# A change to a kernel

A Trainium2 kernel in raw Bass. Each change is traced through the code before it is run; then its result is given, and at the end why.

## The inputs

From the reference program:

~~~python
D_MODEL = 1024
BATCH = 1
SEQ = 1024
DEPTH = 1
DEC_BATCH = 8
DEC_SEQ = 8
PAST_LEN = 1024
PAGE_SIZE = 128
H_M = 4
DH_M = D_MODEL // 2 // H_M
W_M = H_M * DH_M
H_S = 8
DH_S = D_MODEL // 2 // H_S
W_S = H_S * DH_S
N_IN = 4 * W_M + 2 * H_M + 3 * W_S
MLSTM_CHUNK = 64
SB_QBLOCK = 128
SB_BIAS_INIT = -7.0
GATE_SOFTCAP = 15.0
PEER_HEADS = 8
PEER_NKEYS = 128
PEER_NEXPERTS = PEER_NKEYS * PEER_NKEYS
PEER_DKEY = 256
PEER_TOPK = 16
PEER_BLOCK = 128
EPS = 1e-6
kernel_name = 'hymba_mlstm_stickbreak_peer_step'
~~~

The reference program's inputs, by name, type and shape:

~~~text
x_prompt: float32 [1, 1024, 1024]
x_sample: float32 [8, 8, 1024]
cache_sb_k: float32 [1, 80, 128, 8, 64]
cache_sb_v: float32 [1, 80, 128, 8, 64]
state_mlstm_C: float32 [1, 8, 4, 128, 128]
state_mlstm_n: float32 [1, 8, 4, 128]
state_mlstm_m: float32 [1, 8, 4]
page_table: int32 [8, 8]
c_prompt: float32 [1, 1024]
c_sample: float32 [8, 1024]
w_ada: float32 [1, 1024, 6144]
b_ada: float32 [1, 6144]
norm_mix_g: float32 [1, 1024]
norm_ffn_g: float32 [1, 1024]
w_in: float32 [1, 1024, 3592]
b_gates: float32 [1, 8]
qnorm_g: float32 [1, 8, 64]
knorm_g: float32 [1, 8, 64]
sb_bias: float32 [1, 8]
mlstm_head_g: float32 [1, 4, 128]
w_out: float32 [1, 1024, 1024]
w_query: float32 [1, 1024, 2048]
sub_keys_a: float32 [1, 128, 128]
sub_keys_b: float32 [1, 128, 128]
expert_u: float32 [1, 16384, 1024]
expert_v: float32 [1, 16384, 1024]
~~~

## The kernel

This version passes the check below. Parts that the changes do not touch are left out, as marked.

~~~python
from contextlib import ExitStack
import numpy as np
import concourse.bass as bass
from concourse import mybir
ALU = mybir.AluOpType
ACT = mybir.ActivationFunctionType
AX = mybir.AxisListType
F32 = mybir.dt.float32
BF16 = mybir.dt.bfloat16
I32 = mybir.dt.int32
U32 = mybir.dt.uint32
ds = bass.ds
P = 128
D = 1024
KD = D // P
SEQ = 1024
NT = SEQ // P
NB = 8
SQ = 8
NS = NB * SQ
PAST = 1024
PAGE = 128
NPG = PAST // PAGE
HM, DM = 4, 128
HS, DS = 8, 64
WM, WS = HM * DM, HS * DS
NIN = 4 * WM + 2 * HM + 3 * WS
TT = SEQ + NS
CAP = 15.0
EPS = 1e-6
HIDE = -1e30
PH, NK, DK, TK = 8, 128, 128, 16
NE = NK * NK
KX = PH * TK
HT = 32
D0, D1 = 4, 8
TD = (D1 - D0) * P
GATHER_TILES = [0, 1, 2, 3, NT]
# ... lines 39 to 44 stand in the diff
FAR = float(2 * NE)
STEPS, SOFT_STEP = 2 * PH + 1 + PH + PH // 2 + 1, 2 * PH + PH
EXP_LN = "natural_log_exp_and_others"
class Signal:
    def __init__(self, sem, per=1, ahead=0):
        self.sem, self.per, self.ahead = sem, per, ahead
    def at(self, k, n=None):
# ... lines 52 to 54 left out
def build(nc, io):
    ctx = ExitStack()
    with ctx:
        scopes = [(ctx, [])]
        def sem(name):
            scope, held = scopes[-1]
            held.append(scope.enter_context(nc.semaphore(name)))
            return held[-1]
        def pool_dma_sem(name):
            return ctx.enter_context(nc.semaphore(name))
# ... lines 65 to 88 left out
        mod_d = dram("mod_d", (1 + NB, 6 * D))
        mix_d = dram("mix_d", ((NT + 1) * P, 4 * WM))
        sq_d = dram("sq_d", ((NT + 1) * P, WS))
        x1_d = dram("x1_d", ((NT + 1) * P, D))
        shared = dict(nc=nc, pool_dma_sem=pool_dma_sem, io=io, sem=sem, signal=signal, reached=reached, prime=prime,
                      mod_d=mod_d, mix_d=mix_d, sq_d=sq_d, x1_d=x1_d)
        outer = ExitStack()
        with outer:
# ... lines 97 to 103 left out
            with nc.sbuf_tensor("w_in_sb", [P, KD, NIN], F32) as w_in_sb:
# ... lines 105 to 107 left out
            with nc.sbuf_tensor("cols", [P, NT + 1, P], F32) as cols, \
                 nc.sbuf_tensor("bm_rows", [HM, TT], F32) as bm_rows, \
                 nc.sbuf_tensor("carry_all", [P, HM, NT + NB], F32) as carry_all, \
                 nc.sbuf_tensor("w_out_sb", [P, KD, D], F32) as w_out:
# ... lines 112 to 114 left out
                with nc.sbuf_tensor("hcat_s", [P, D], F32) as hcat_s, \
                     nc.sbuf_tensor("past_K", [P, 2, NPG, WS], F32) as Kp, \
                     nc.sbuf_tensor("past_V", [P, 2, NPG, WS], F32) as Vp, \
                     nc.sbuf_tensor("past_rows", [P, NB * NPG], I32) as rows:
                    shared.update(hcat_s=hcat_s, Kp=Kp, Vp=Vp, rows=rows, past_v_in=pool_dma_sem("past_v_in"),
                                  past_k_in=[pool_dma_sem(f"past_k_in{n}") for n in range(4)])
                    phase(sample_mlstm, **shared)
                    phase(sample_attention, **shared)
# ... lines 123 to 130 stand in the diff
    NC_, CH = 6 * D // 512, 512
    NBUF = 3
    with ExitStack() as ctx:
        sb = lambda n, s, d=F32: ctx.enter_context(nc.sbuf_tensor(n, s, d))
        ps = lambda n, s, d=F32: ctx.enter_context(nc.psum_tensor(n, s, d))
        R = 1 + NB
# ... lines 137 to 166 left out
        def _(pool):
# ... lines 168 to 171 left out
            for n in range(NC_):
                if n >= 2:
                    pool.wait_ge(mod_added, n - 1)
                bias = io["b_ada"][0:1, n * CH:(n + 1) * CH].broadcast_to([R, CH])
# ... lines 176 to 230 left out
def load_rows(eng, dst, mod_d, col, sample):
    if sample:
        src = mod_d[1:1 + NB, col:col + D].unsqueeze(1).broadcast_to([NB, SQ, D])
    else:
        src = mod_d[0:1, col:col + D].broadcast_to([P, D])
    return eng.dma_start(dst, src)
def projection(nc, io, sem, signal, reached, prime, mod_d, mix_d, sq_d, ident, w_in_sb, w_in_loaded, gate_rows, **_):
    with ExitStack() as ctx:
        sb = lambda n, s, d=F32: ctx.enter_context(nc.sbuf_tensor(n, s, d))
        ps = lambda n, s, d=F32: ctx.enter_context(nc.psum_tensor(n, s, d))
        x = sb("x", [P, D])
        gain, shift = sb("gain", [P, D]), sb("shift", [P, D])
# ... lines 243 to 249 left out
        ssq, ssh = sb("ssq", [P, 1]), sb("ssh", [P, 2, HS])
        rstd, rsh = sb("rstd", [P, 1]), sb("rsh", [P, 2, HS])
# ... lines 252 to 258 left out
        consts_in, mods_in = sem("consts_in"), sem("mods_in")
        x_in, x_free = signal("x_in", 16), signal("x_free", 1, 1)
# ... lines 261 to 264 left out
        gate_a, gate_v, gate_t, gate_c = signal("gate_a", 2), signal("gate_v", 3), signal("gate_t"), signal("gate_c")
# ... lines 266 to 283 left out
            def load(k, sample):
                reached(sp, x_free, x_free.ago(k))
                if sample:
                    load_rows(sp, gain[0:NS, :], mod_d, D, True).then_inc(mods_in, 16)
                    load_rows(sp, shift[0:NS, :], mod_d, 0, True).then_inc(mods_in, 16)
                    sp.wait_ge(mods_in, 64)
                    sp.dma_start(x[0:NS, :], io["x_sample"].rearrange("b q d -> (b q) d")).then_inc(x_in.sem, 16)
                else:
                    sp.dma_start(x[:, :], io["x_prompt"][0, ds(k * P, P), :]).then_inc(x_in.sem, 16)
# ... lines 293 to 452 left out
def gates(nc, io, sem, signal, reached, ident, gate_rows, cols, bm_rows, carry_all, sel_head, **_):
    NCH = NT + NB
    with ExitStack() as ctx:
        sb = lambda n, s, d=F32: ctx.enter_context(nc.sbuf_tensor(n, s, d))
        ps = lambda n, s, d=F32: ctx.enter_context(nc.psum_tensor(n, s, d))
# ... lines 458 to 548 left out
    SLOTS = NT * HS
    with ExitStack() as ctx:
        sb = lambda n, s, d=F32: ctx.enter_context(nc.sbuf_tensor(n, s, d))
        ps = lambda n, s, d=F32: ctx.enter_context(nc.psum_tensor(n, s, d))
        gate_a = sb("gate_a_rows", [P, D])
# ... lines 554 to 556 left out
        after = sb("after", [P, P])
# ... lines 558 to 568 left out
        den, ssq, fac = sb("den", [P, 2, HM]), sb("m_ssq", [P, HM]), sb("fac", [P, HM])
# ... lines 570 to 602 left out
            def load(k):
                if k >= 1:
                    sp.wait_ge(mix_free, k)
                    sp.wait_ge(up_out, k)
                sp.dma_start(mx[:, :, :], mix_d[k * P:(k + 1) * P, :].rearrange("p (j n) -> p j n", j=4)).then_inc(mix_in, 16)
                sp.dma_start(v1[:, :, 0:DM], mix_d[k * P:(k + 1) * P, 2 * WM:3 * WM].rearrange("p (h n) -> p h n", h=HM)).then_inc(mix_in, 16)
# ... lines 609 to 962 left out
    at = bass.IndirectOffsetOnAxis(rows[:, g * 2 * NPG + n:g * 2 * NPG + n + 1], 0)
# ... lines 964 to 967 left out
        sb = lambda n, s, d=F32: ctx.enter_context(nc.sbuf_tensor(n, s, d))
# ... lines 969 to 983 left out
        den, ssq, fac, junk = sb("s_den", [NS, 2, HM]), sb("s_ssq", [NS, HM]), sb("s_fac", [NS, HM]), sb("s_junk", [NS, P])
        table, table_f = sb("s_table", [P, NB * NPG], I32), sb("s_table_f", [P, NB * NPG])
        lane, lane_f = sb("s_lane", [P, 1], I32), sb("s_lane_f", [P, 1])
        table_in, lane_set, rows_set = sem("s_table_in"), sem("s_lane_set"), sem("s_rows_set")
        psQ, psN, psE = ps("s_psQ", [P, 2 * HM, NS]), ps("s_psN", [P, NBH]), ps("s_psE", [P, 512])
# ... lines 989 to 1015 left out
            def keep(a, pattern, base, cm, fill):
                pool.affine_select(out=a, in_=a, compare_op=ALU.is_ge, fill=fill, base=base, pattern=pattern, channel_multiplier=cm)
                pool.drain()
# ... lines 1019 to 1176 left out
        sb = lambda n, s, d=F32: ctx.enter_context(nc.sbuf_tensor(n, s, d))
        ps = lambda n, s, d=F32: ctx.enter_context(nc.psum_tensor(n, s, d))
        gate_a = sb("a_gate", [NS, D])
# ... lines 1180 to 1191 left out
        bias = sb("a_bias", [P, 1])
# ... lines 1193 to 1227 left out
            def keep(a, pattern, base, cm, op=ALU.is_ge, fill=0.0):
                pool.affine_select(out=a, in_=a, compare_op=op, fill=fill, base=base, pattern=pattern, channel_multiplier=cm)
                pool.drain()
# ... lines 1231 to 1458 left out
        sb = lambda n, s, d=F32, new=sb: new(f"{name}_{n}", s, d)
# ... lines 1460 to 1464 left out
        self.found, self.found_i = sb("found", [P, KX]), sb("found_i", [P, KX], I32)
        self.gates, self.gsum = sb("gates", [P, PH, TK]), sb("gsum", [P, PH])
# ... lines 1467 to 1469 left out
def choose(dve, c, scores, scores_in, soft_v, soft_a, nth):
# ... lines 1471 to 1518 left out
    dve.tensor_reduce(c.gsum[:, :], c.gates[:, :, :], AX.X, ALU.add)
    dve.drain()
    dve.reciprocal(c.gsum[:, :], c.gsum[:, :])
    dve.drain()
# ... lines 1523 to 1545 stand in the diff
        ps = lambda n, s, d=F32: ctx.enter_context(nc.psum_tensor(n, s, d))
        ident = sb("r_ident", [P, P])
        hT_g = sb("hT_g", [P, KD, P])
        w_q = sb("w_query_sb", [P, 2, KD, 512])
        sub, sub_rows = sb("sub_keys_T", [P, 2, NK]), sb("sub_keys", [P, 2, NK])
        gain, shift = sb("r_gain", [P, D]), sb("r_shift", [P, D])
        xp, hf = sb("r_x", [P, 2, D]), sb("hf", [P, D])
        qT = sb("qT", [P, 2, 4, P])
        sc, sg = sb("scores", [P, 2, 2 * PH, NK]), sb("scores_g", [P, 2 * PH, NK])
        c = Choice(sb, "r")
        number, number_i = sb("number", [P, NK]), sb("number_i", [P, NK], I32)
        ab = sb("ab", [P, 2, KX])
        ssq, rstd = sb("r_ssq", [P, 1]), sb("r_rstd", [P, 1])
# ... lines 1559 to 1591 stand in the diff
                    sp.wait_ge(q_out, n - 1)
                sp.dma_start(w_q[:, n % 2, :, :], io["w_query"][0, :, n % NG * 512:(n % NG + 1) * 512].rearrange("(k p) n -> p k n", p=P)).then_inc(wq_in[n % 2], 16)
            def keep(d, quarter):
                q = d * (P // HT) + quarter
                sp.wait_ge(g_kept, d * (P // GT) + (quarter + 1) * HT // GT)
                sp.dma_start(G_d[q], gs[:, q % NS_, :, :]).then_inc(g_stored[q % NS_], 16)
            load(0)
            for n, name in enumerate(("sub_keys_a", "sub_keys_b")):
                sp.dma_start(sub_rows[:, n, :], io[name][0]).then_inc(sub_in, 16)
# ... lines 1601 to 1631 stand in the diff
        def _(pool):
            pool.iota(number_i[:, :], [[1, NK]], base=0, channel_multiplier=0)
# ... lines 1634 to 1636 left out
            pool.affine_select(out=ident[:, :], in_=ident[:, :], compare_op=ALU.not_equal, fill=1.0, base=0,
# ... lines 1638 to 1643 stand in the diff
            pe.wait_ge(set_up, 1)
            pe.transpose(psT[:, 0:NK], sub_rows[:, 0, :], ident[:, :])
            pe.transpose(psT[:, NK:2 * NK], sub_rows[:, 1, :], ident[:, :]).then_inc(sub_t, 1)
            pe.wait_ge(sub_c, 1)
            def turn(i):
                pe.wait_ge(h_d, i + 1)
# ... lines 1650 to 1668 left out
            def score(i, g):
                n = NG * i + g
                pe.wait_ge(q_copied, n + 1)
                if n >= 1:
                    pe.wait_ge(sc_copied, n)
                for u in range(4):
# ... lines 1675 to 1681 stand in the diff
                pe.transpose(psT[:, P:2 * P], ab[:, 1, :], ident[:, :])
                pe.transpose(psT[:, 2 * P:3 * P], c.gates[:, :, :].rearrange("p h k -> p (h k)"), ident[:, :]).then_inc(made_t, 1)
            def spread(i):
                pe.wait_ge(oa_set, i + 1)
                pe.wait_ge(ob_set, i + 1)
                if i >= 2:
                    pe.wait_ge(g_kept, i - 1)
                for t in range(GT):
# ... lines 1690 to 1711 stand in the diff
            def norm(i):
                act.wait_ge(ssq_d, i + 1)
                act.activation(rstd[:, :], ssq[:, :], ACT.Ln, scale=1.0 / D, bias=EPS)
                act.drain()
                act.activation(rstd[:, :], rstd[:, :], ACT.Exp, scale=-0.5).then_inc(rstd_d, 1)
            def keep_turned(i, k):
                act.wait_ge(h_t, i + 1)
                if not is_dense(k) and nth_kept[k] >= 1:
                    act.wait_ge(q_out, NG * (before(k) + 1))
                act.activation(turned(k, slice(0, 4)), psT[:, 0:512].rearrange("p (j t) -> p j t", t=P)[:, :, 0:rows(k)], ACT.Copy).then_inc(hT_a, 1)
            def copy_queries(i, g):
                n = NG * i + g
                act.wait_ge(q_out, n + 1)
                if n >= 2:
                    act.wait_ge(sc_out, n - 1)
                act.activation(qT[:, n % 2, :, :], psQ[:, :].rearrange("p (j t) -> p j t", t=P), ACT.Copy).then_inc(q_copied, 1)
# ... lines 1728 to 1737 stand in the diff
                for t in range(GT):
                    m = act.activation(oa[:, i % NO, t, :], oa[:, i % NO, t, :], ACT.Copy, scale=kT[:, d % 2, 2, n * GT + t:n * GT + t + 1])
                m.then_inc(oa_set, 1)
            def keep(i):
                q, t0 = i * GT // HT, i * GT % HT
                act.wait_ge(g_out, i + 1)
# ... lines 1744 to 1761 stand in the diff
                        if 2 <= at < 2 + NG:
# ... lines 1763 to 1770 stand in the diff
            dve.tensor_copy(sub[:, :, :], psT[:, 0:2 * NK].rearrange("p (a n) -> p a n", a=2)).then_inc(sub_c, 1)
# ... lines 1772 to 1790 stand in the diff
                dve.drain()
                dve.tensor_tensor(hf[:, :], hf[:, :], shift[:, :], ALU.add).then_inc(h_d, 1)
                dve.drain()
                dve.sem_inc(x_free, 1)
            def keep_turned(i, k):
                dve.wait_ge(h_t, i + 1)
                if not is_dense(k) and nth_kept[k] >= 1:
                    dve.wait_ge(q_out, NG * (before(k) + 1))
                dve.tensor_copy(turned(k, slice(4, 8)), psT[:, 512:1024].rearrange("p (j t) -> p j t", t=P)[:, :, 0:rows(k)]).then_inc(hT_v, 1)
            def keep_picks(d):
                dve.wait_ge(made_t, d + 1)
                dve.tensor_copy(kT[:, d % 2, :, :], psT[:, 0:3 * P].rearrange("p (j t) -> p j t", t=P)).then_inc(kT_set, 1)
                dve.drain()
            def hot(i, d, n):
# ... lines 1805 to 1813 stand in the diff
                dve.tensor_scalar(ab[:, 0, :], ab[:, 1, :], ROUND, -ROUND, ALU.add, ALU.add)
                dve.drain()
# ... lines 1816 to 1838 stand in the diff
                    next(pieces, None)
# ... lines 1840 to 1857 stand in the diff
    FOLD, RIPE, KEEP, LOAD = PB, 2 * PB, 3 * PB, 4 * PB
    with ExitStack() as ctx:
        sb = lambda n, s, d=F32: ctx.enter_context(nc.sbuf_tensor(n, s, d))
        ps = lambda n, s, d=F32: ctx.enter_context(nc.psum_tensor(n, s, d))
# ... lines 1862 to 1866 left out
        g = sb("e_g", [P, 2, TD // HT, GA, HT])
        W = sb("e_W", [P, NW, TD])
        gate, gate_s = sb("e_gate", [P, D]), sb("e_gate_s", [NS, D])
        x1 = sb("e_x1", [P, D])
# ... lines 1871 to 1877 stand in the diff
        set_up = sem("e_setup")
# ... lines 1879 to 1881 left out
        pu_in, pv_in = [pool_dma_sem(f"pick_u_in{i}") for i in range(NGU)], [pool_dma_sem(f"pick_v_in{i}") for i in range(NGV)]
        xg_in, xr_in, fold_in, y_kept = pool_dma_sem("x_rows_in"), pool_dma_sem("x1_rows_in"), pool_dma_sem("fold_in"), pool_dma_sem("y_rows_kept")
        dotted, acted, spent, y_set = sem("dotted"), sem("acted"), sem("spent"), sem("y_set")
        sc_in = pool_dma_sem("sc_in")
        soft_v, soft_a, made = sem("e_soft_v"), sem("e_soft_a"), sem("e_made")
        block = ctx.enter_context(nc.Block())
        u_rows = io["expert_u"][0].rearrange("(a b) d -> a b d", b=P)
        v_rows = io["expert_v"][0].rearrange("(a b) d -> a b d", b=P)
        half_cols = lambda half: slice(half * 512, (half + 1) * 512)
        fin_x = lambda k: u[:, k, :] if k < NU else uT[:, 0, :, :].rearrange("p c e -> p (c e)")
        pace = lambda q: (first[q] - first[q - 1]) // STEPS
# ... lines 1893 to 1899 stand in the diff
            load_rows(sp, gate_s[:, :], mod_d, 5 * D, True).then_inc(gate_in, 16)
            load_rows(sp, gate[:, :], mod_d, 5 * D, False).then_inc(gate_in, 16)
# ... lines 1902 to 1919 left out
            sp.wait_ge(h_out, NK)
            for k in range(ND):
                sp.dma_start(fin_x(k), x1_d[(D0 + k) * P:(D0 + k + 1) * P, :]).then_inc(x1_in, 16)
            for k in range(ND):
                sp.wait_ge(f_done, k + 1)
                sp.dma_start(io["y_prompt"][0, (D0 + k) * P:(D0 + k + 1) * P, :], fin_x(k)).then_inc(f_kept, 16)
            sp.wait_ge(f_kept, 16 * ND)
        @block.gpsimd
# ... lines 1928 to 1934 stand in the diff
            pool.affine_select(out=ident[:, :], in_=ident[:, :], compare_op=ALU.not_equal, fill=1.0, base=0,
# ... lines 1936 to 1966 stand in the diff
                if q >= 1 and j == KEEP:
                    keep(q - 1)
                if j == LOAD:
                    load_x(q)
            def keep(q):
                tile = jobs[q][0]
                pool.wait_ge(y_set, q + 1)
                if q == QS:
                    pool.dma_start(io["y_sample"].rearrange("b q d -> (b q) d"), x1[0:NS, :]).then_inc(y_kept, 16)
                else:
                    pool.dma_start(io["y_prompt"][0, tile * P:(tile + 1) * P, :], x1[:, :]).then_inc(y_kept, 16)
# ... lines 1978 to 2034 left out
        def _(act):
            act.preload_act_table_set("gelu_and_others")
            def keep(a, half):
                act.wait_ge(u_turned, 2 * a + half + 1)
                if a >= 2 and half == 0:
                    act.wait_ge(h_out, a - 1)
                act.activation(uT[:, a % 2, 4 * half:4 * half + 4, :], psU[:, half, :].rearrange("p (j e) -> p j e", e=P), ACT.Copy).then_inc(u_kept, 1)
# ... lines 2042 to 2044 left out
            def soften(q):
                act.wait_ge(soft_v, q)
                act.activation(c.gates[:, :, :], c.gates[:, :, :], ACT.Exp).then_inc(soft_a, 1)
            gelus, softs = 0, 0
            keep(0, 0)
            keep(0, 1)
            for a in range(NK):
                b, t = divmod(a, NBK)
                if a + 1 < NK:
                    keep(a + 1, 0)
                    keep(a + 1, 1)
                act.wait_ge(h_out, a + 1)
                if a >= NW:
                    act.wait_ge(y_out, UNITS * ((a - NW) // NBK + 1))
                act.activation(W[:, a % NW, :], psH[a % 2][:, :], ACT.Gelu).then_inc(h_act, 1)
                done = picks_by(a) if not (t == 0 and b >= 1) else min(by_tiles(a + 1) + beside(UNITS * b), PICKS)
                while (gelus + 1) * PB <= done:
                    pick_gelu(gelus)
                    gelus += 1
                    if softs < len(soft_at) and soft_at[softs] < gelus * PB:
                        softs += 1
                        soften(softs)
            while gelus < PICKS // PB:
                pick_gelu(gelus)
                gelus += 1
            assert softs == len(soft_at)
        @block.vector
        def _(dve):
# ... lines 2073 to 2095 left out
            def keep_choice(q):
                dve.tensor_copy(ids[:, q % 2, :], c.found_i[:, :])
                dve.tensor_copy(pick_gates[:, q % 2, :], c.gates[:, :, :].rearrange("p h k -> p (h k)"))
                dve.drain()
# ... lines 2100 to 2107 stand in the diff
                dve.tensor_tensor_reduce(junk[:, :], gu[:, i % NGU, :], xg[:, :], 1.0, 0.0, ALU.mult, ALU.add,
                                         dot[:, i // PB % 2, i % PB:i % PB + 1]).then_inc(dotted, 1)
            def spend_pick(i):
                q = job_of(i)
                j = i - first[q]
# ... lines 2113 to 2123 stand in the diff
                                             op0=ALU.mult, op1=ALU.add).then_inc(spent, 1)
                if q == QS + 1 and j == RIPE - 1:
                    dve.wait_ge(fold_in, 16)
                    rows_out(QS, slice(0, NS), acc[0:NS, QS % 2, :], gate_s)
# ... lines 2128 to 2187 left out
def kernel(**inputs):
# ... lines 2189 to 2191 left out
    arrays, io = {}, {}
    for name in _INS:
        a = np.ascontiguousarray(inputs[name])
        arrays[f"in_{name}"] = a
        io[name] = nc.dram_tensor(f"in_{name}", a.shape, mybir.dt.from_np(a.dtype), kind="ExternalInput").ap()
    for name, shape in _OUTS:
        io[name] = nc.dram_tensor(f"out_{name}", shape, F32, kind="ExternalOutput").ap()
# ... lines 2199 to 2201 left out
~~~

## The check

Each version is built for the chip and then run in the instruction-level simulator with its race detector on. The run must end, and the outputs must be finite and agree with the reference within bounds. A version can fail by a data race, a semaphore race, a deadlock, NaN or inf, wrong values, a read of memory that it has not written, or a refusal by the build. The simulator fills memory that was never written with NaN and refuses most reads of bytes that still belong to an earlier tile.

## Change 1, to the kernel above

~~~diff
--- before.py
+++ after.py
@@ -39,6 +39,7 @@
 JOB_TILES = [NT, 0, 1, 2, 3]
 hf_at = lambda k: GATHER_TILES.index(k) * P
 LOW = -3e38
+QR = 32
 ROW_N = [TK // (i + 1) for i in range(TK)]
 ROW_AT = [sum(ROW_N[:i]) for i in range(TK)]
 NC = sum(ROW_N)
@@ -123,8 +124,12 @@
         G_d = dram("G_d", (TD // HT, P, NK, HT))
         hf_d = dram("hf_d", (hf_at(NT) + NS, D))
         sc_d = dram("sc_d", (len(GATHER_TILES) - 1, P, 2 * PH, NK))
-        with nc.sbuf_tensor("XT", [P, KD, TD], F32) as XT,              nc.sbuf_tensor("ids", [P, 2, KX], I32) as ids,              nc.sbuf_tensor("pick_gates", [P, 2, KX], F32) as pick_gates:
-            shared.update(XT=XT, G_d=G_d, hf_d=hf_d, sc_d=sc_d, ids=ids, pick_gates=pick_gates)
+        with nc.sbuf_tensor("XT", [P, KD, TD], F32) as XT, \
+             nc.sbuf_tensor("ids", [P, 2, KX], I32) as ids, \
+             nc.sbuf_tensor("pick_gates", [P, 2, KX], F32) as pick_gates, \
+             nc.sbuf_tensor("x_rows", [P, D], F32) as xg, \
+             nc.sbuf_tensor("acc", [P, 2, D], F32) as acc:
+            shared.update(XT=XT, G_d=G_d, hf_d=hf_d, sc_d=sc_d, ids=ids, pick_gates=pick_gates, xg=xg, acc=acc)
             phase(routing, **shared)
             phase(apply, **shared)
 def modulation(nc, io, sem, pool_dma_sem, signal, reached, prime, mod_d, ident, w_in_sb, w_in_loaded, **_):
@@ -1523,23 +1528,26 @@
     dve.tensor_tensor(c.gates[:, :, :], c.gates[:, :, :], c.gsum[:, :].unsqueeze(2).broadcast_to([P, PH, TK]), ALU.mult)
     dve.drain()
     yield
-def routing(nc, io, sem, mod_d, x1_d, XT, G_d, hf_d, sc_d, ids, pick_gates, **_):
-    NG, GT, NS_, NO = 4, 8, 3, 3
+def routing(nc, io, sem, pool_dma_sem, mod_d, x1_d, XT, G_d, hf_d, sc_d, ids, pick_gates, xg, acc, **_):
+    NG, GT, NS_, NO, NR = 4, 8, 2, 3, 4
     ND = D1 - D0
     ROUND = 1.5 * 2.0 ** 23
     rows = lambda k: P if k < NT else NS
     is_dense = lambda k: D0 <= k < D1
-    rest = [k for k in range(NT + 1) if not is_dense(k)]
-    turns = {-1: [D0]}
-    for j in range(ND):
-        n = len(rest)
-        turns[j] = [D0 + j + 1] * (j + 1 < ND) + rest[j * n // ND:(j + 1) * n // ND]
-    turns[ND] = []
-    asked = [k for j in range(-1, ND + 1) for k in turns[j]]
+    rest = [k for k in range(NT) if not is_dense(k)]
+    turns = {-1: [NT], 0: [D0, rest[0]], 1: [D0 + 1, rest[1]], ND: rest[2:], ND + 1: []}
+    for j in range(2, ND):
+        turns[j] = [D0 + j]
+    chosen = [NT] + list(range(D0, D1))
+    asked = [k for j in range(-1, ND + 2) for k in turns[j]]
     SLOTS = 16
     begin = lambda j, r: r * SLOTS // max(len(turns[j]), 2)
     GS = GATHER_TILES
-    assert sorted(asked) == list(range(NT + 1)) and rest == GS and asked[-1] == NT == JOB_TILES[0]
+    assert sorted(asked) == list(range(NT + 1)) and asked[0] == NT == JOB_TILES[0]
+    def rows_by(j, s):
+        t = max((j - 1) * SLOTS + s, 0)
+        return min(2 * max(t - 1, 0), QR) + min(max(t - QR // 2 - 4, 0), QR)
+    GELU = QR // 2 + 3
     nth_kept = {k: n for n, k in enumerate([k for k in asked if not is_dense(k)])}
     with ExitStack() as ctx:
         sb = lambda n, s, d=F32: ctx.enter_context(nc.sbuf_tensor(n, s, d))
@@ -1559,33 +1567,33 @@
         kT = sb("kT", [P, 2, 3, P])
         oa, ob = sb("hot_a", [P, NO, GT, NK]), sb("hot_b", [P, NO, GT, NK])
         gs = sb("G_stage", [P, NS_, NK, HT])
+        row = sb("r_rows", [P, NR, D])
+        dot, wgt = sb("r_dot", [P, QR]), sb("r_w", [P, QR])
         psT, psQ, psS, psG = ps("r_psT", [P, D]), ps("r_psQ", [P, 512]), ps("r_psS", [P, 512]), ps("psG", [P, 2, GT, NK])
         mods_in, sub_in, set_up, sub_t, sub_c = sem("r_mods_in"), sem("sub_in"), sem("r_setup"), sem("sub_t"), sem("sub_c")
         x_in, x_free, wq_in = [sem(f"r_x_in{i}") for i in range(2)], sem("r_x_free"), [sem(f"wq_in{i}") for i in range(2)]
         ssq_d, rstd_d, h_d, h_t, hT_a, hT_v = (sem(f"r_{n}") for n in ("ssq_d", "rstd_d", "h_d", "h_t", "hT_a", "hT_v"))
         q_out, q_copied, sc_out, sc_copied = sem("q_out"), sem("q_copied"), sem("sc_out"), sem("sc_copied")
         soft_v, soft_a, made, made_t, kT_set = sem("soft_v"), sem("soft_a"), sem("made"), sem("made_t"), sem("kT_set")
-        hf_kept, sg_kept, halves_in = sem("hf_kept"), sem("sg_kept"), sem("halves_in")
+        hf_kept, sg_kept, halves_in = sem("hf_kept"), sem("sg_kept"), pool_dma_sem("halves_in")
+        hf_nt, xg_in, row_in = sem("hf_nt"), pool_dma_sem("r_xg_in"), [pool_dma_sem(f"r_row_in{i}") for i in range(NR)]
+        row_used, acted = sem("r_row_used"), sem("r_acted")
         oa_hot, oa_set, ob_set, g_out, g_kept = sem("oa_hot"), sem("oa_set"), sem("ob_set"), sem("g_out"), sem("g_kept")
         g_stored = [sem(f"g_stored{i}") for i in range(NS_)]
         block = ctx.enter_context(nc.Block())
         turned = lambda k, js: XT[:, js, (k - D0) * P:(k - D0 + 1) * P] if is_dense(k) else hT_g[:, js, 0:rows(k)]
-        scores = lambda k: sc[:, (k - D0) % 2] if is_dense(k) else sg
+        scores = lambda k: sc[:, (k - D0) % 2] if is_dense(k) else sc[:, 1] if k == NT else sg
         before = lambda k: max(asked.index(m) for m in GS if asked.index(m) < asked.index(k))
         def in_turn(j, s):
             return [(asked.index(k), k, s - begin(j, r)) for r, k in enumerate(turns[j])]
         @block.sync
         def _(sp):
-            load_rows(sp, gain[:, :], mod_d, 4 * D, False).then_inc(mods_in, 16)
-            load_rows(sp, shift[:, :], mod_d, 3 * D, False).then_inc(mods_in, 16)
+            load_rows(sp, gain[0:NS, :], mod_d, 4 * D, True).then_inc(mods_in, 16)
+            load_rows(sp, shift[0:NS, :], mod_d, 3 * D, True).then_inc(mods_in, 16)
             def load(i):
                 k = asked[i]
                 if i >= 2:
                     sp.wait_ge(x_free, i - 1)
-                if k == NT:
-                    sp.wait_ge(x_free, i)
-                    load_rows(sp, gain[0:NS, :], mod_d, 4 * D, True).then_inc(mods_in, 16)
-                    load_rows(sp, shift[0:NS, :], mod_d, 3 * D, True).then_inc(mods_in, 16)
                 sp.dma_start(xp[0:rows(k), i % 2, :], x1_d[k * P:k * P + rows(k), :]).then_inc(x_in[i % 2], 16)
             def load_query(n):
                 if n >= 2:
@@ -1601,31 +1609,28 @@
             load_query(0)
             load_query(1)
             load(1)
-            for j in range(-1, ND + 1):
+            sp.wait_ge(x_free, 1)
+            load_rows(sp, gain[:, :], mod_d, 4 * D, False).then_inc(mods_in, 16)
+            load_rows(sp, shift[:, :], mod_d, 3 * D, False).then_inc(mods_in, 16)
+            for j in range(-1, ND + 2):
                 for s in range(SLOTS):
                     for i, k, at in in_turn(j, s):
-                        if at == 0 and i + 2 < len(asked) and asked[i + 2] != NT:
+                        if at == 0 and i + 2 < len(asked):
                             load(i + 2)
-                        if at == 2 and i + 1 < len(asked) and asked[i + 1] == NT:
-                            load(i + 1)
                         if at == 1 and not is_dense(k):
                             sp.wait_ge(h_d, i + 1)
-                            sp.dma_start(hf_d[hf_at(k):hf_at(k) + rows(k), :], hf[0:rows(k), :]).then_inc(hf_kept, 16)
+                            sp.dma_start(hf_d[hf_at(k):hf_at(k) + rows(k), :], hf[0:rows(k), :]).then_inc(hf_nt if k == NT else hf_kept, 16)
                         if 2 <= at < 2 + NG and NG * i + at < NG * len(asked):
                             load_query(NG * i + at)
                         if at == 3 + NG and not is_dense(k) and k != NT:
                             sp.wait_ge(sc_copied, NG * (i + 1))
                             sp.dma_start(sc_d[GS.index(k), 0:rows(k), :, :], sg[0:rows(k), :, :]).then_inc(sg_kept, 16)
-                    if j >= 1 and s % 4 == 3 and s > 3:
-                        keep(j - 1, s // 4 - 1)
-                if j >= 1:
-                    keep(j - 1, P // HT - 1)
-            sp.wait_ge(hf_kept, 16 * len(GS))
+                    if j >= 2 and s % 4 == 3 and s > 3:
+                        keep(j - 2, s // 4 - 1)
+                if j >= 2:
+                    keep(j - 2, P // HT - 1)
+            sp.wait_ge(hf_kept, 16 * (len(GS) - 1))
             sp.wait_ge(sg_kept, 16 * (len(GS) - 1))
-            sp.wait_ge(made, ND + 1)
-            sp.dma_start(ids[NS:P, 0, 0:KX // 2], c.found_i[0:NS, KX // 2:KX]).then_inc(halves_in, 16)
-            sp.dma_start(pick_gates[NS:P, 0, 0:KX // 2], c.gates[0:NS, :, :].rearrange("p h k -> p (h k)")[:, KX // 2:KX]).then_inc(halves_in, 16)
-            sp.wait_ge(halves_in, 32)
             for i in range(NS_):
                 sp.wait_ge(g_stored[i], 16 * len(range(i, ND * P // HT, NS_)))
         @block.gpsimd
@@ -1638,6 +1643,18 @@
                                pattern=[[-1, P]], channel_multiplier=1)
             pool.drain()
             pool.sem_inc(set_up, 1)
+            pool.wait_ge(made, 1)
+            pool.dma_start(ids[NS:P, 0, 0:KX // 2], c.found_i[0:NS, KX // 2:KX]).then_inc(halves_in, 16)
+            pool.dma_start(pick_gates[NS:P, 0, 0:KX // 2], c.gates[0:NS, :, :].rearrange("p h k -> p (h k)")[:, KX // 2:KX]).then_inc(halves_in, 16)
+            pool.wait_ge(hf_nt, 16)
+            for half in range(2):
+                pool.dma_start(xg[half * NS:(half + 1) * NS, :], hf_d[hf_at(NT):hf_at(NT) + NS, :]).then_inc(xg_in, 16)
+            pool.wait_ge(halves_in, 32)
+            for n in range(2 * QR):
+                j, table = n % QR, io["expert_u" if n < QR else "expert_v"][0]
+                if n >= NR:
+                    pool.wait_ge(row_used, n - NR + 1)
+                pool.indirect_dma_start(row[:, n % NR, :], None, table, bass.IndirectOffsetOnAxis(ids[:, 0, j:j + 1], 0)).then_inc(row_in[n % NR], 16)
         @block.tensor
         def _(pe):
             pe.wait_ge(sub_in, 32)
@@ -1675,7 +1692,7 @@
                     m = pe.matmul(psS[:, u * P:(u + 1) * P], qT[:, n % 2, u, :], sub[:, u % 2, :], start=True, stop=True)
                 m.then_inc(sc_out, 1)
             def turn_picks(d, last):
-                pe.wait_ge(made, d + 1)
+                pe.wait_ge(made, d + 2)
                 pe.wait_ge(hT_a, last)
                 pe.wait_ge(hT_v, last)
                 pe.transpose(psT[:, 0:P], ab[:, 0, :], ident[:, :])
@@ -1690,22 +1707,22 @@
                     m = pe.matmul(psG[:, i % 2, t, :], ob[:, i % NO, t, :], oa[:, i % NO, t, :], start=True, stop=True)
                 m.then_inc(g_out, 1)
             done = 0
-            for j in range(-1, ND + 1):
+            for j in range(-1, ND + 2):
                 for s in range(SLOTS):
-                    if s == 0 and j >= 1:
-                        turn_picks(j - 1, done)
+                    if s == 0 and j >= 2:
+                        turn_picks(j - 2, done)
                     for i, k, at in in_turn(j, s):
                         if at == 1:
-                            if j >= 1:
-                                pe.wait_ge(kT_set, j)
+                            if j >= 2:
+                                pe.wait_ge(kT_set, j - 1)
                             turn(i)
                             done = i + 1
                         if 2 <= at < 2 + NG:
                             queries(i, k, at - 2)
                         if 3 <= at < 3 + NG:
                             score(i, at - 3)
-                    if j >= 1:
-                        spread((j - 1) * SLOTS + s)
+                    if j >= 2:
+                        spread((j - 2) * SLOTS + s)
         @block.scalar
         def _(act):
             act.preload_act_table_set(EXP_LN)
@@ -1728,10 +1745,10 @@
             def copy_scores(i, k, g):
                 n = NG * i + g
                 act.wait_ge(sc_out, n + 1)
-                if g == 0 and is_dense(k) and k - D0 >= 2:
-                    act.wait_ge(made, k - D0 - 1)
-                if g == 0 and not is_dense(k) and nth_kept[k] >= 1:
-                    act.wait_ge(sg_kept, 16 * nth_kept[k])
+                if g == 0 and is_dense(k) and k - D0 >= 1:
+                    act.wait_ge(made, k - D0)
+                if g == 0 and not is_dense(k) and nth_kept[k] >= 2:
+                    act.wait_ge(sg_kept, 16 * (nth_kept[k] - 1))
                 act.activation(scores(k)[:, 4 * g:4 * g + 4, :], psS[:, :].rearrange("p (j t) -> p j t", t=P), ACT.Copy).then_inc(sc_copied, 1)
             def gate_a(i, d, n):
                 act.wait_ge(oa_hot, i + 1)
@@ -1744,18 +1761,24 @@
                 if t0 == 0 and q >= NS_:
                     act.wait_ge(g_stored[q % NS_], 16 * (q // NS_))
                 act.activation(gs[:, q % NS_, :, t0:t0 + GT], psG[:, i % 2, :, :].rearrange("p t a -> p a t"), ACT.Copy).then_inc(g_kept, 1)
-            for j in range(-1, ND + 1):
+            for j in range(-1, ND + 2):
                 for s in range(SLOTS):
                     if 0 <= j <= ND and s == 13:
                         act.wait_ge(soft_v, j + 1)
                         act.activation(c.gates[:, :, :], c.gates[:, :, :], ACT.Exp).then_inc(soft_a, 1)
+                    if (j - 1) * SLOTS + s == GELU:
+                        act.wait_ge(row_used, QR)
+                        act.preload_act_table_set("gelu_and_others")
+                        act.activation(dot[:, :], dot[:, :], ACT.Gelu).then_inc(acted, 1)
+                        act.preload_act_table_set(EXP_LN)
                     for i, k, at in in_turn(j, s):
                         if at == 0:
                             norm(i)
-                    if j >= 1:
-                        gate_a((j - 1) * SLOTS + s, j - 1, s)
+                    if j >= 2:
+                        if j <= ND:
+                            gate_a((j - 2) * SLOTS + s, j - 2, s)
                         if s >= 1:
-                            keep((j - 1) * SLOTS + s - 1)
+                            keep((j - 2) * SLOTS + s - 1)
                     for i, k, at in in_turn(j, s):
                         if at == 1:
                             keep_turned(i, k)
@@ -1763,8 +1786,8 @@
                             copy_queries(i, at - 2)
                         if 3 <= at < 3 + NG:
                             copy_scores(i, k, at - 3)
-                if j >= 1:
-                    keep(j * SLOTS - 1)
+                if j >= 2:
+                    keep((j - 1) * SLOTS - 1)
         @block.vector
         def _(dve):
             dve.wait_ge(sub_t, 1)
@@ -1772,19 +1795,18 @@
             dve.tensor_copy(number[:, :], number_i[:, :])
             choose_start(dve, c)
             def norm_sum(i, k):
-                if i == 0:
-                    dve.wait_ge(mods_in, 32)
-                if k == NT:
-                    dve.wait_ge(mods_in, 64)
                 dve.wait_ge(x_in[i % 2], 16 * (i // 2 + 1))
                 if i >= 1:
                     dve.wait_ge(h_t, i)
-                    kept_before = sum(not is_dense(m) for m in asked[:i])
+                    dve.wait_ge(hf_nt, 16)
+                    kept_before = sum(not is_dense(m) for m in asked[1:i])
                     if kept_before:
                         dve.wait_ge(hf_kept, 16 * kept_before)
                 dve.tensor_tensor_reduce(hf[:, :], xp[:, i % 2, :], xp[:, i % 2, :], 1.0, 0.0, ALU.mult, ALU.add, ssq[:, :]).then_inc(ssq_d, 1)
                 dve.drain()
             def norm_scale(i):
+                if i <= 1:
+                    dve.wait_ge(mods_in, 32 * (i + 1))
                 dve.wait_ge(rstd_d, i + 1)
                 dve.drain()
                 dve.scalar_tensor_tensor(out=hf[:, :], in0=xp[:, i % 2, :], scalar=rstd[:, 0:1], in1=gain[:, :], op0=ALU.mult, op1=ALU.mult)
@@ -1805,9 +1827,17 @@
                 at = slice(n * GT, (n + 1) * GT)
                 if i >= NO:
                     dve.wait_ge(g_out, i - NO + 1)
-                for which, o, done in ((0, oa, oa_hot), (1, ob, ob_set)):
-                    dve.tensor_tensor(o[:, i % NO, :, :], number[:, :].unsqueeze(1).broadcast_to([P, GT, NK]),
-                                      kT[:, d % 2, which, at].unsqueeze(2).broadcast_to([P, GT, NK]), ALU.is_equal).then_inc(done, 1)
+                if d == ND - 1:
+                    for t in range(GT):
+                        col = n * GT + t
+                        m = dve.tensor_scalar(oa[:, i % NO, t, :], number[:, :], kT[:, d % 2, 0, col:col + 1], kT[:, d % 2, 2, col:col + 1],
+                                              ALU.is_equal, ALU.mult)
+                    m.then_inc(oa_set, 1)
+                else:
+                    dve.tensor_tensor(oa[:, i % NO, :, :], number[:, :].unsqueeze(1).broadcast_to([P, GT, NK]),
+                                      kT[:, d % 2, 0, at].unsqueeze(2).broadcast_to([P, GT, NK]), ALU.is_equal).then_inc(oa_hot, 1)
+                dve.tensor_tensor(ob[:, i % NO, :, :], number[:, :].unsqueeze(1).broadcast_to([P, GT, NK]),
+                                  kT[:, d % 2, 1, at].unsqueeze(2).broadcast_to([P, GT, NK]), ALU.is_equal).then_inc(ob_set, 1)
             def split():
                 dve.tensor_scalar(ab[:, 1, :], c.found[:, :], (NK - 1) / 2.0, 1.0 / NK, ALU.subtract, ALU.mult)
                 dve.drain()
@@ -1816,23 +1846,40 @@
                 dve.scalar_tensor_tensor(out=ab[:, 1, :], in0=ab[:, 0, :], scalar=-float(NK), in1=c.found[:, :], op0=ALU.mult, op1=ALU.add)
                 dve.drain()
                 dve.sem_inc(made, 1)
-            for j in range(-1, ND + 1):
+            def use_row(n):
+                dve.wait_ge(row_in[n % NR], 16 * (n // NR + 1))
+                if n == 0:
+                    dve.wait_ge(xg_in, 32)
+                if n == QR:
+                    dve.wait_ge(acted, 1)
+                    dve.tensor_tensor(wgt[:, :], dot[:, :], pick_gates[:, 0, 0:QR], ALU.mult)
+                dve.drain()
+                j, r = n % QR, row[:, n % NR, :]
+                if n < QR:
+                    m = dve.tensor_tensor_reduce(acc[:, 1, :], r, xg[:, :], 1.0, 0.0, ALU.mult, ALU.add, dot[:, j:j + 1])
+                elif j == 0:
+                    m = dve.tensor_scalar(acc[:, 0, :], r, wgt[:, 0:1], None, ALU.mult)
+                else:
+                    m = dve.scalar_tensor_tensor(out=acc[:, 0, :], in0=r, scalar=wgt[:, j:j + 1], in1=acc[:, 0, :], op0=ALU.mult, op1=ALU.add)
+                m.then_inc(row_used, 1)
+            used = 0
+            for j in range(-1, ND + 2):
                 if 0 <= j <= ND:
-                    k = D0 + j if j < ND else NT
+                    k = chosen[j]
                     first = NG * asked.index(k)
                     scores_in = lambda u: dve.wait_ge(sc_copied, first + u // 4 + 1)
                     pieces = choose(dve, c, scores(k), scores_in, soft_v, soft_a, j)
                 else:
                     pieces = iter(())
                 for s in range(SLOTS):
-                    if s == 0 and j >= 1:
-                        keep_picks(j - 1)
+                    if s == 0 and j >= 2:
+                        keep_picks(j - 2)
                     for i, k, at in in_turn(j, s):
                         if at == 0:
                             norm_sum(i, k)
                     next(pieces, None)
-                    if j >= 1:
-                        hot((j - 1) * SLOTS + s, j - 1, s)
+                    if j >= 2:
+                        hot((j - 2) * SLOTS + s, j - 2, s)
                     for i, k, at in in_turn(j, s):
                         if at == 0:
                             norm_scale(i)
@@ -1840,18 +1887,25 @@
                     for i, k, at in in_turn(j, s):
                         if at == 1:
                             keep_turned(i, k)
-                if 0 <= j < ND:
+                    while used < rows_by(j, s):
+                        use_row(used)
+                        used += 1
+                if j == 0:
+                    dve.tensor_copy(ids[0:NS, 0, 0:KX // 2], c.found_i[0:NS, 0:KX // 2])
+                    dve.tensor_copy(pick_gates[0:NS, 0, 0:KX // 2], c.gates[0:NS, :, :].rearrange("p h k -> p (h k)")[:, 0:KX // 2])
+                    dve.drain()
+                    dve.sem_inc(made, 1)
+                elif j <= ND and j >= 1:
                     split()
-            dve.tensor_copy(ids[0:NS, 0, 0:KX // 2], c.found_i[0:NS, 0:KX // 2])
-            dve.tensor_copy(pick_gates[0:NS, 0, 0:KX // 2], c.gates[0:NS, :, :].rearrange("p h k -> p (h k)")[:, 0:KX // 2]).then_inc(made, 1)
-def apply(nc, io, sem, pool_dma_sem, mod_d, x1_d, XT, G_d, hf_d, sc_d, ids, pick_gates, **_):
+def apply(nc, io, sem, pool_dma_sem, mod_d, x1_d, XT, G_d, hf_d, sc_d, ids, pick_gates, xg, acc, **_):
     NBK, NU, NW, NY, GA = 8, 3, 9, 4, 4
     ND = D1 - D0
     NBLK = NK // NBK
     UNITS = 2 * ND
     NGU, NGV, PB, LAG = 5, 4, 8, 12
-    jobs = [(k, KX if k < NT else KX // 2) for k in JOB_TILES]
+    jobs = [(k, KX if k < NT else KX // 2 - QR) for k in JOB_TILES]
     QS = 0
+    column = lambda q, j: j + QR if q == QS else j
     PICKS = sum(n for _, n in jobs)
     first = [sum(n for _, n in jobs[:q]) for q in range(len(jobs))]
     job_of = lambda i: max(q for q in range(len(jobs)) if first[q] <= i)
@@ -1871,7 +1925,6 @@
         sc = sb("e_scores", [P, 2 * PH, NK])
         c = Choice(sb, "e")
         gu, gv = sb("pick_u", [P, NGU, D]), sb("pick_v", [P, NGV, D])
-        xg, acc = sb("x_rows", [P, D]), sb("acc", [P, 2, D])
         junk = sb("e_junk", [P, D], BF16)
         dot, wgt = sb("pick_dot", [P, 2, PB]), sb("pick_w", [P, 2, PB])
         psU, psH, psY = ps("psU", [P, 2, 512]), [ps(f"psH{i}", [P, 512]) for i in range(2)], [ps(f"psY{i}", [P, 512]) for i in range(NY)]
@@ -1893,7 +1946,7 @@
         piece_at = {first[q - 1] + n * pace(q): (q, n) for q in range(1, len(jobs)) for n in range(STEPS)}
         soft_at = [i for i, (q, n) in piece_at.items() if n == SOFT_STEP]
         beside = lambda units: units * 2
-        by_tiles = lambda tiles: tiles * 5 // 2
+        by_tiles = lambda tiles: tiles * 9 // 4
         picks_by = lambda a: min(by_tiles(a + 1) + beside(UNITS * (max(a - 1, 0) // NBK)), PICKS)
         @block.sync
         def _(sp):
@@ -1928,7 +1981,6 @@
         def _(pool):
             def load_scores(q):
                 pool.dma_start(sc[:, :, :], sc_d[GATHER_TILES.index(jobs[q][0])]).then_inc(sc_in, 16)
-            load_scores(1)
             pool.iota(c.far_i[:, :], [[1, NC]], base=0, channel_multiplier=0)
             pool.memset(ident[:, :], 0.0)
             pool.drain()
@@ -1936,31 +1988,27 @@
                                pattern=[[-1, P]], channel_multiplier=1)
             pool.drain()
             pool.sem_inc(set_up, 1)
+            load_scores(1)
             def fetch_u(i):
                 q = job_of(i)
                 tile, j = jobs[q][0], i - first[q]
-                if j == 0:
-                    if q >= 1:
-                        pool.wait_ge(made, q)
-                        if q + 1 < len(jobs):
-                            load_scores(q + 1)
-                        pool.wait_ge(dotted, i)
-                    if q == QS:
-                        for half in range(2):
-                            pool.dma_start(xg[half * NS:(half + 1) * NS, :], hf_d[hf_at(NT):hf_at(NT) + NS, :]).then_inc(xg_in, 16)
-                    else:
-                        pool.dma_start(xg[:, :], hf_d[hf_at(tile):hf_at(tile) + P, :]).then_inc(xg_in, 16)
+                if j == 0 and q >= 1:
+                    pool.wait_ge(made, q)
+                    if q + 1 < len(jobs):
+                        load_scores(q + 1)
+                    pool.wait_ge(dotted, i)
+                    pool.dma_start(xg[:, :], hf_d[hf_at(tile):hf_at(tile) + P, :]).then_inc(xg_in, 16)
                 if i >= NGU:
                     pool.wait_ge(dotted, i - NGU + 1)
                 pool.indirect_dma_start(gu[:, i % NGU, :], None, io["expert_u"][0],
-                                        bass.IndirectOffsetOnAxis(ids[:, q % 2, j:j + 1], 0)).then_inc(pu_in[i % NGU], 16)
+                                        bass.IndirectOffsetOnAxis(ids[:, q % 2, column(q, j):column(q, j) + 1], 0)).then_inc(pu_in[i % NGU], 16)
             def fetch_v(i):
                 q = job_of(i)
                 j = i - first[q]
                 if i >= NGV:
                     pool.wait_ge(spent, i - NGV + 1)
                 pool.indirect_dma_start(gv[:, i % NGV, :], None, io["expert_v"][0],
-                                        bass.IndirectOffsetOnAxis(ids[:, q % 2, j:j + 1], 0)).then_inc(pv_in[i % NGV], 16)
+                                        bass.IndirectOffsetOnAxis(ids[:, q % 2, column(q, j):column(q, j) + 1], 0)).then_inc(pv_in[i % NGV], 16)
                 if q == QS + 1 and j == FOLD:
                     pool.wait_ge(spent, first[q])
                     pool.dma_start(acc[0:NS, QS % 2, :], acc[NS:P, QS % 2, :], accum_op=ALU.add).then_inc(fold_in, 16)
@@ -2100,8 +2148,8 @@
                 dve.sem_inc(made, 1)
             def dot_pick(i):
                 q = job_of(i)
-                if i == first[q]:
-                    dve.wait_ge(xg_in, 16 * (q + 2))
+                if i == first[q] and q >= 1:
+                    dve.wait_ge(xg_in, 16 * q)
                 dve.wait_ge(pu_in[i % NGU], 16 * (i // NGU + 1))
                 if i <= LAG:
                     dve.drain()
@@ -2113,11 +2161,11 @@
                 m, o = divmod(i, PB)
                 if o == 0:
                     dve.wait_ge(acted, m + 1)
-                    dve.tensor_tensor(wgt[:, m % 2, :], dot[:, m % 2, :], pick_gates[:, q % 2, j:j + PB], ALU.mult)
+                    dve.tensor_tensor(wgt[:, m % 2, :], dot[:, m % 2, :], pick_gates[:, q % 2, column(q, j):column(q, j) + PB], ALU.mult)
                 dve.wait_ge(pv_in[i % NGV], 16 * (i // NGV + 1))
                 dve.drain()
                 sums_q = acc[:, q % 2, :]
-                if i == first[q]:
+                if i == first[q] and q != QS:
                     dve.tensor_scalar(sums_q, gv[:, i % NGV, :], wgt[:, m % 2, o:o + 1], None, ALU.mult).then_inc(spent, 1)
                 else:
                     dve.scalar_tensor_tensor(out=sums_q, in0=gv[:, i % NGV, :], scalar=wgt[:, m % 2, o:o + 1], in1=sums_q,
~~~

### Trace

1. The hunks, in order.
   - `QR = 32` is added. `xg` and `acc` move to the outer scope.
   - Routing: `NS_` 3→2, and `NR = 4` row buffers plus `dot` and `wgt` are added. `turns` is reordered so that tile NT comes first. `scores(NT)` becomes `sc[:, 1]`.
   - New semaphores: `hf_nt`, `xg_in`, `row_in`, `row_used`, `acted`. `halves_in` becomes a pool semaphore.
   - Sync: the sample gain/shift loads come first and the prompt ones after `x_free` 1. The halves DMAs move to gpsimd, which also gains 64 gathers.
   - PE, ACT and DVE: picks start one turn later. ACT gains a Gelu. DVE gains `use_row`, and `hot` gets a fused form for the last tile.
   - Apply: job QS shrinks to 32 picks through `column`. `xg` and `acc` are inherited. `by_tiles` drops to 9/4.

2. Order of tiles: `turns` gives -1:[8], 0:[4,0], 1:[5,1], 2:[6], 3:[7], 4:[2,3], 5:[]. So `asked` = [8,4,0,5,1,6,7,2,3]. A second tile begins at s=8 and its `at == 3 + NG` falls on s=15, inside the turn.

3. Are the score buffers overwritten early? NT uses `sc[:, 1]`. Tile 5 waits `made` 1, tile 6 `made` 2, tile 7 `made` 3. These match the chooses of NT, 4 and 5. For `sg`, `nth_kept` of tiles 0,1,2,3 is 1,2,3,4, so tile 1 waits `sg_kept` 16. The line `act.wait_ge(sg_kept, 16 * (nth_kept[k] - 1))` closes it.

4. gain/shift order: `norm_scale(0)` waits `mods_in` 32. Sync then waits `x_free` 1 before the prompt loads, which are waited for at 64. No other increment can meet the first wait.

5. Rows of tile NT when it is first: `load(0)` runs `sp.dma_start(xp[0:rows(k), i % 2, :], ...)` with rows = 64. Gain and shift are loaded into `[0:NS, :]`. Then `norm_sum(0)` runs `dve.tensor_tensor_reduce(hf[:, :], xp[:, i % 2, :], xp[:, i % 2, :], ...)` over all 128 partitions. Who wrote `xp[64:128, 0, :]`? Before the change NT was the ninth tile (i=8, slot 0), and earlier tiles had filled all 128 rows of that slot. Now i=0, and no printed line writes partitions 64–127 of slot 0 before this read.

6. Could an unseen line fill them? Both norm functions' operands are printed, as is sync's list. Three pool lines before the `affine_select` on `ident` are left out. In apply the same place holds the `far_i` iota, a memset of `ident` and a drain. Nothing on DVE in `norm_sum(0)` waits for pool beyond what came earlier, and no printed line names an `xp` fill. The suspicion stands: these bytes are unwritten, or hold an earlier phase's tensor.

7. The same again: `norm_scale(0)` reads `gain[:, :]`, and `hf` is then shifted by `shift[:, :]`. The DMAs that fill partitions 64–127 of both come only after `x_free` 1. `copy_queries` also copies all of `psQ`, while the NT operand `hT_g[:, js, 0:64]` has 64 columns. The matmul lines are left out.

8. Halves DMA against the next choose: pool reads `c.found_i` after `made` 1. DVE's first `use_row` is at j=1, s=2, since `rows_by(1,2)` = 2. Its `row_in` wait follows pool's `halves_in` 32. By then only early pieces of the second choose have run, and the final gates come late (`SOFT_STEP` 24). The body of `choose` is left out, so the exact write is not visible.

9. Gather ring: gather n≥4 waits `row_used` n-3. DVE waits `row_in[n % 4]` at 16·(n//4+1), one gather per semaphore in flight. ACT's Gelu is at t=19, when DVE has issued 32 rows (t=17). Row 32 falls at t=21 and waits `acted`. No cycle appears.

10. `oa_set` is now raised by ACT (i<48) and by DVE (i≥48). Can DVE's raise meet PE's wait for i=46? `hot(48)` follows `keep_picks(3)`, which waits `made_t` 4. PE raises that after `spread(47)`, which waited `oa_set` 48. That chain closes it.

11. `gs` with two slots: at s=9 ACT writes q=2 after `g_stored[0]`. Sync stored q=0 at s=7, after `g_kept` 4. This advances. The two pointer scalars of the new `tensor_scalar` are both fp32, which VectorE requires to match (the Trainium skill, VectorE page).

12. Space: routing grows by 16 (row) + 12 (`xg`, `acc`) + 0.25 − 16 (one `gs` slot) KiB. Visible tensors come to roughly 194 KiB of about 208. `Choice` is partly unseen, so the total cannot be formed.

13. Apply: `first[1]` = 32, so `pace(1)` = 32 // 30 = 1, where it was 64 // 30 = 2. Pieces sit at picks 0..29 and `soft_at[0]` = 24. ACT softens once `soft_at[softs] < gelus * PB`, so after the fourth Gelu, which covers picks 24–31. If that Gelu waits for 32 dots and piece 29 (the printed gate normalisation) waits for `soft_a`, DVE stops near pick 29 with at most 30 dots. That is a cycle. Before, softening came after 56 dots and piece 29 at pick 58. The lines that place the pieces and hold those waits are left out, so this is likely but not fully shown.

14. Weighing: step 5 occurs on every schedule, in routing's first tile, with reader and writer both printed. Step 13 lies in the later phase and would hang it if the read were tolerated. The check names a read of unwritten memory, or of an earlier tile's bytes, as a failure. The forecast is that the run stops at the NT norm reading `xp` partitions 64–127, with the deadlock in apply second.

Verdict before the run: it reads memory that it has not written, or goes out of bounds (chance of passing: 7 in 100).

### Result

The version read memory that it had not written, or went out of bounds.

~~~text
RuntimeError: Attempt to read data for sbuf tensor r_x (id: 149) accessed memory that's potentially conflicting with
  - past_K (line 117, 
~~~

## Trying a fix

Step 5 found it: the message's `r_x` (id 149) is `xp`, whose unwritten partitions 64–127 overlap the earlier `past_K` of line 117; the text is cut there. Valid padding is needed there, in step 7's `gain`, `shift` and query columns; step 13's likely cycle needs earlier softening.

~~~diff
--- before.py
+++ after.py
@@ -1742,5 +1742,9 @@
                 if n >= 2:
                     act.wait_ge(sc_out, n - 1)
-                act.activation(qT[:, n % 2, :, :], psQ[:, :].rearrange("p (j t) -> p j t", t=P), ACT.Copy).then_inc(q_copied, 1)
+                live = rows(asked[i])
+                made_q = psQ[:, :].rearrange("p (j t) -> p j t", t=P)[:, :, 0:live]
+                for t0 in range(0, P, live):
+                    m = act.activation(qT[:, n % 2, :, t0:t0 + live], made_q, ACT.Copy)
+                m.then_inc(q_copied, 1)
             def copy_scores(i, k, g):
                 n = NG * i + g
@@ -1795,4 +1799,8 @@
             dve.tensor_copy(number[:, :], number_i[:, :])
             choose_start(dve, c)
+            dve.memset(xp[NS:P, 0, :], 0.0)
+            dve.memset(gain[NS:P, :], 0.0)
+            dve.memset(shift[NS:P, :], 0.0)
+            dve.drain()
             def norm_sum(i, k):
                 dve.wait_ge(x_in[i % 2], 16 * (i // 2 + 1))
@@ -2108,9 +2116,9 @@
                 done = picks_by(a) if not (t == 0 and b >= 1) else min(by_tiles(a + 1) + beside(UNITS * b), PICKS)
                 while (gelus + 1) * PB <= done:
+                    if softs < len(soft_at) and soft_at[softs] < (gelus + 1) * PB:
+                        softs += 1
+                        soften(softs)
                     pick_gelu(gelus)
                     gelus += 1
-                    if softs < len(soft_at) and soft_at[softs] < gelus * PB:
-                        softs += 1
-                        soften(softs)
             while gelus < PICKS // PB:
                 pick_gelu(gelus)
~~~

The zero fills precede `norm_sum(0)` on DVE, and `x_free` orders the prompt loads after them. Copying the 64 sample queries into both halves of `qT` keeps every row valid for `choose` without ties. Softening before the Gelu of picks 24–31 needs only piece 24, so piece 29 should no longer wait on later dots. No space or semaphore count changes. Left-out query, `choose` and `apply` lines, and races in the new gather ring, remain the risk. Chance of passing: 66 in 100.

The patched version deadlocked.

~~~text
DeadlockException: Deadlock detected!
simulate(): machine quiescent with 41 timeline(s) still parked — deadlock:
  core 0 I-13541: parked on SemWait { wait: SyncWait { sync_type: semaphore, id: 188, ant_name: Some("e_y_out"), wait_mode: sem_ge_imm, wait_value: Some(16), wait_reg: None }, receive_overhead_ns: 0 }
  core 0 I-14425: parked on SemWait { wait: SyncWait { sync_type: semaphore, id: 169, ant_name: Some("dotted"), wait_mode: sem_ge_imm, wait_value: Some(61), wait_reg: None }, receive_overhead_ns: 8 }
  core 0 I-18859: parked on DeviceAcquire { device: Engine { engine: PE, component: WAIT_STAGE }, role: OTHER, parts: DeviceParts { mask: 65535, mode: 0 } }
  core 0 I-18859: parked on SemWait { wait: SyncWait { sync_type: semaphore, id: 187, ant_name: Some("e_y_added"), wait_mode: sem_ge_imm, wait_value: Some(11), wait_reg: None }, receive_overhead_ns: 29 }
[cut]
~~~

### A second try, on top of the first

The first try's read fault is gone, and a fault that it hid shows. The message, cut at the end, parks one timeline on `dotted` 61, one on `e_y_out` 16 and one on `e_y_added` 11. By `dotted, i - NGU + 1` with `NGU` 5, the second is pool at `fetch_u(65)`, so DVE has likely stopped after 60 dots. With `LAG` 12 it is then likely at spend 47, which is `RIPE - 1` = 15 of the job after `QS`: `rows_out(QS, ...)`. The change cut job `QS` to `KX // 2 - QR` = 32 picks, j 0 to 31, while `if j == LOAD` asks for `4 * PB` = 32. So `load_x(0)` never runs, and `rows_out` likely waits for those `x1` rows. Job `QS` needs its load at its last pick; the other jobs keep theirs.

~~~diff
--- before.py
+++ after.py
@@ -2023,5 +2023,5 @@
                 if q >= 1 and j == KEEP:
                     keep(q - 1)
-                if j == LOAD:
+                if j == min(LOAD, jobs[q][1] - 1):
                     load_x(q)
             def keep(q):
~~~

For job `QS` the minimum is 31, so the load is issued 16 picks before spend 47; for the others it stays 32. Each job loads once, so counts match, and `keep(0)` at pick 56 still comes before `load_x(1)` at pick 64. Fold, ripe and keep retain their offsets from `first[1]`. The bodies of `load_x` and `rows_out` are left out, and the rest of apply has not yet been reached, so a later count could still fail. Chance of passing: 84 in 100.

The patched version passed the check.

The run confirms that the `r_x` read and the `apply` deadlock are gone; the patched version was not run on a chip. No part of the change is given up. No run tested the `gain` and `shift` fills, the `qT` copies or the moved `soften` alone. "Job `QS` needs its load at its last pick" is too strict: an earlier pick would serve. The second cause guessed at `rows_out` and `load_x`, both left out.

## Why change 1 failed

The rule comes from the check: most reads of bytes that still belong to an earlier tensor are refused. The same full-height reads passed before because NT was last, i = 8, also in slot 0, and the 128-row tiles i = 0, 2, 4, 6 had already filled that slot.

The second fault's rule: a step tied to one index inside a job, as `if j == LOAD` is, runs only if the job is longer than that index. With `KX // 2` = 64 picks, job `QS` still reached 32.

Whether a chip is harmed by the first read is unclear. The surplus rows hold old data, and the printed lines that hand on the results (the `hf_d` store, `keep_turned`, the copies into `ids` and `pick_gates`) keep only `0:rows(k)` or `0:NS`, but the transpose and query matmul lines are left out. If those lines too keep the surplus rows apart, the fills and the `qT` copies change no result and only make the reads acceptable to the check.

The trace in hindsight. The forecast was right about the first stop. Step 5 decided it, with reader and writer both printed. Recounted: `asked` = [8,4,0,5,1,6,7,2,3]; `GELU` = 19; `STEPS` = 30. Step 6's doubt about an unseen fill is settled by the message. Step 7 named further readers of the same rows.

A deadlock in apply did come second, but not at the place that step 13 named. Its arithmetic holds: `pace(1)` = 1, `soft_at[0]` = 24, softening only after the Gelu for 32 dots. The first try had already moved `soften` before `pick_gelu`, so three Gelus (24 dots) suffice, and no run shows that cycle by itself. The deadlock that did show came from `LOAD` = 32 against a job of 32 picks. No step of the trace compared `FOLD`, `RIPE`, `KEEP` and `LOAD` with the shorter job.

To carry over. When a change moves a short tile to the front of a loop that reuses full-height buffers, check every full-partition read of its first pass: rows that earlier full tiles used to fill are now unwritten. When it shortens a job, check every step tied to a fixed index in that job: one at or past the new length never runs.
